# A change to a kernel

A Trainium2 kernel in Tile for eight cores. Each change is traced through the code before it is run; then its result is given, and at the end why.

## The inputs

From the reference program:

~~~python
D_MODEL = 1024
BATCH = 1
SEQ = 1024
DEPTH = 1
GRID_W = 64
CTX_LEN = 256
MIX_WIDTH = D_MODEL
ATTN_WIDTH = D_MODEL // 2
HEAD_DIM = 64
N_Q_HEADS = ATTN_WIDTH // HEAD_DIM
N_KV_HEADS = 2
GQA_GROUP = N_Q_HEADS // N_KV_HEADS
WINDOW = 128
BLOCK = 128
CONV_WIDTH_CH = MIX_WIDTH - ATTN_WIDTH
CONV_KERNEL = 31
FFN_HIDDEN = 2816
FFN_CONV = 3
ROPE_BASE = 10000.0
ROPE_AXIS_DIM = HEAD_DIM // 2
NORM_EPS = 1e-6
NEG_INF = -1e30
Q_COLS = N_Q_HEADS * HEAD_DIM
KV_COLS = N_KV_HEADS * HEAD_DIM
GLU_COLS = 2 * CONV_WIDTH_CH
IN_COLS = Q_COLS + 2 * KV_COLS + GLU_COLS
kernel_name = "hybrid_window_gqa_conformer_convffn_dit_layer"
_drawn_inputs = setup_float32
def setup_float32(seed: int = 0) -> dict:
    key = jax.random.key(0)
    ks = jax.random.split(key, 24)
    f32 = jnp.float32
    def nrm(k, shape, scale):
        return jax.random.normal(k, shape, f32) * scale
    L = DEPTH
    return {
        "x": nrm(ks[0], (BATCH, SEQ, D_MODEL), 1.0),
        "c": nrm(ks[1], (BATCH, D_MODEL), 1.0),
        "ctx": nrm(ks[2], (BATCH, CTX_LEN, D_MODEL), 1.0),
        "c_ctx": nrm(ks[3], (D_MODEL,), 1.0),
        "w_mod": nrm(ks[4], (L, D_MODEL, 6 * D_MODEL), 0.5 * D_MODEL ** -0.5),
        "b_mod": nrm(ks[5], (L, 6 * D_MODEL), 0.02),
        "norm_mix_w": 1.0 + nrm(ks[6], (L, D_MODEL), 0.02),
        "w_in": nrm(ks[7], (L, D_MODEL, IN_COLS), D_MODEL ** -0.5),
        "q_norm_w": 1.0 + nrm(ks[8], (L, HEAD_DIM), 0.02),
        "k_norm_w": 1.0 + nrm(ks[9], (L, HEAD_DIM), 0.02),
        "sink_logit": nrm(ks[10], (L, N_Q_HEADS), 0.5),
        "conv_w": nrm(ks[11], (L, CONV_KERNEL, CONV_WIDTH_CH), CONV_KERNEL ** -0.5),
        "conv_b": nrm(ks[12], (L, CONV_WIDTH_CH), 0.02),
        "conv_norm_w": 1.0 + nrm(ks[13], (L, CONV_WIDTH_CH), 0.02),
        "conv_norm_b": nrm(ks[14], (L, CONV_WIDTH_CH), 0.02),
        "w_out": nrm(ks[15], (L, MIX_WIDTH, D_MODEL), MIX_WIDTH ** -0.5),
        "norm_ffn_w": 1.0 + nrm(ks[16], (L, D_MODEL), 0.02),
        "w_up": nrm(ks[17], (L, D_MODEL, 2 * FFN_HIDDEN), D_MODEL ** -0.5),
        "ffn_conv_w": nrm(ks[18], (L, FFN_CONV, 2 * FFN_HIDDEN), FFN_CONV ** -0.5),
        "ffn_conv_b": nrm(ks[19], (L, 2 * FFN_HIDDEN), 0.02),
        "w_down": nrm(ks[20], (L, FFN_HIDDEN, D_MODEL), FFN_HIDDEN ** -0.5),
    }
def setup_float32(seed=0):
    import zlib
    import numpy as np
    out = dict(_drawn_inputs(seed))
    spreads = {}
    factors = {'ctx': 4.848,
     'b_mod': 2.882,
     'norm_mix_w': 8.0,
     'q_norm_w': 8.0,
     'k_norm_w': 8.0,
     'sink_logit': 8.0,
     'conv_b': 21.568,
     'conv_norm_w': 31.651,
     'conv_norm_b': 31.278,
     'norm_ffn_w': 8.0,
     'ffn_conv_b': 8.0}
    for name, (base, spread) in spreads.items():
        noise = np.random.default_rng([zlib.crc32(name.encode()), seed]).standard_normal(out[name].shape)
        drawn = base * np.exp(spread * noise) if base else spread * noise
        out[name] = jnp.asarray(drawn.astype(out[name].dtype))
    for name, factor in factors.items():
        out[name] = (out[name] * factor).astype(out[name].dtype)
    return out
def setup_inputs():
    return {k: jnp.asarray(v).astype(jnp.bfloat16) for k, v in setup_float32(0).items()}
~~~

## The kernel

This version passes the check below. Parts that the changes do not touch are left out, as marked.

~~~python
import numpy as np
import ml_dtypes
import concourse.bass as bass
from concourse import mybir
from concourse.libnrt import (
    PhysicalAddress,
    get_dma_mask_from_physical,
    logical_to_physical_core_id,
)
F32 = mybir.dt.float32
BF = mybir.dt.bfloat16
ACT = mybir.ActivationFunctionType
ALU = mybir.AluOpType
AX = mybir.AxisListType
POOL = mybir.EngineType.Pool
SPE = mybir.EngineType.SP
D = 1024
EPS = 1e-6
KC = 31
NARMS = 512
KVW = 258
CLAMP = 44.0
def input_shard_spec():
    return {
        "w_down": (None, "hbm", None),
        "x": (None, ("core_a", "core_b", "hbm"), None),
        "ctx": (None, ("core_a", "core_b", "hbm"), None),
    }
def _tables():
    inv = 10000.0 ** (-np.arange(0, 32, 2, dtype=np.float32) / 32.0)
    s = np.arange(1024)
    ang_r = (s // 64).astype(np.float32)[:, None] * inv
    ang_c = (s % 64).astype(np.float32)[:, None] * inv
    ang = np.concatenate([ang_r, ang_r, ang_c, ang_c], axis=-1)
    sgn = np.concatenate([-np.ones(16), np.ones(16)] * 2).astype(np.float32)
    pcf = np.concatenate([np.cos(ang), np.sin(ang) * sgn], 1).astype(np.float32).reshape(8, 128, 128)
    pcm = np.zeros((8, 128, 512), np.float32)
    q = np.arange(128)[:, None]
    k = np.arange(128)[None, :]
    for c in range(8):
        mp = np.where((k >= q) & (c != 0), 0.0, -1e30)
        mn = np.where((k <= q) & (c != 7), 0.0, -1e30)
        pcm[c] = np.concatenate([mp, mn, mp.T, mn.T], axis=1)
    return pcf, pcm.astype(ml_dtypes.bfloat16)
def _peer(arm, r):
    lg = arm.logical - arm.logical % 8 + r
    phys = logical_to_physical_core_id(lg, arm.node_id_4, trn_type="TRN2")
    return phys, PhysicalAddress.from_phys(phys, node_id=arm.node_id_4)
def _pick(mask, used, n):
    out = 0
    for i in range(16):
        b = 1 << i
        if mask & b and not used & b:
            out |= b
            n -= 1
            if n == 0:
                return out
    raise AssertionError("engines")
class _Ordered:
    def __init__(self, tc, eng):
        self._tc, self._eng = tc, eng
    def __getattr__(self, name):
        f = getattr(self._eng, name)
        def call(*a, **k):
            r = f(*a, **k)
            self._tc.keep_in_program_order(r)
            return r
        return call
def kernel(tc, ins, outs):
    nc = tc.nc
    V, S, T = _Ordered(tc, nc.vector), _Ordered(tc, nc.scalar), _Ordered(tc, nc.tensor)
    G, SY, SD = nc.gpsimd, _Ordered(tc, nc.sync), S
    out = outs[0]
    pcf_np, pcm_np = _tables()
    pcf_d = nc.inline_tensor(pcf_np, name="pcf")
    pcm_d = nc.inline_tensor(pcm_np, name="pcm")
    id_np = np.eye(128, dtype=np.float32)
    idb_d = nc.inline_tensor(id_np.astype(ml_dtypes.bfloat16), name="idb")
    dm_np = np.zeros((8, 8, 128), np.float32)
    for i in range(8):
        dm_np[i, i] = -1.0
    dm_d = nc.inline_tensor(dm_np.reshape(8, 1024).astype(ml_dtypes.bfloat16), name="dm")
    with tc.tile_pool(name="sb", bufs=1) as sb, tc.tile_pool(name="wk", bufs=2) as wk, tc.tile_pool(
        name="ps", bufs=5, space=bass.MemoryType.PSUM
    ) as ps, tc.tile_pool(name="pl", bufs=1, space=bass.MemoryType.PSUM) as pl:
        def bank(name, dt=F32):
            return ps.tile([128, 512 if dt == F32 else 1024], dt, name=name, tag="bank")
        def lbank(i, name, dt=F32):
            t = pl.tile([128, 512], F32, name=name, tag=f"L{i}")
            return t[:] if dt == F32 else t[:].bitcast(BF)
        def view(arena, kb, shape, dt=BF):
            n = int(np.prod(shape[1:])) * (2 if dt == F32 else 1)
            ap = arena[0 : shape[0], int(kb * 512) : int(kb * 512) + n]
            if dt == F32:
                ap = ap.bitcast(F32)
            if len(shape) == 2:
                return ap
            names = "abcd"[: len(shape) - 1]
            return ap.rearrange(
                f"p ({' '.join(names)}) -> p {' '.join(names)}", **{c: v for c, v in zip(names[1:], shape[2:])}
            )
        def after(inst, dep):
            tc.add_manual_dep(
                inst.ins,
                dep.ins.name,
                mybir.DependencyInfo(mybir.DependencyClass.Sync, mybir.DependencyReason.DATA),
                reason="order",
            )
        def t(shape, dt, name):
            return sb.tile(shape, dt, name=name)
# ... lines 111 to 123 left out
        PIECES = [(0, 256), (256, 512), (512, 768), (768, 1024)]
# ... lines 125 to 131 left out
        def warm2(n):
            w = bank("warm2")
            for _ in range(n):
                T.matmul(w[:], onesm[:], wsrc[:], start=True, stop=True)
        def warm(n):
            w = lbank(2, "warm")
            for _ in range(n):
                T.matmul(w, onesm[:], wsrc[:], start=True, stop=True)
        V.memset(halo[:], 0.0)
        V.memset(uhalo[:], 0.0)
# ... lines 142 to 144 left out
        with tc.collective(replica_groups=groups, shared_outs=shared, sems=13) as cc:
            s_mod1, s_mod2, s_ctx, s_kv, s_u0, s_u1, s_h2, s_pa, s_pb, *s_g = cc.sems
            pid = nc.sync.partition_id()
            par = nc.sync.snap(pid % 2)
            S.preload_act_table_set("natural_log_exp_and_others")
            w_mod = ins["w_mod"][0]
# ... lines 151 to 154 left out
            SD.dma_start(xr[:], ins["x"][0])
            idb = t([128, 128], BF, "idb_s")
            SD.dma_start(idb[:], idb_d[:])
            xc = t([32, D], BF, "xc")
            SD.dma_start(xc[:], ins["ctx"][0])
# ... lines 160 to 162 left out
            wm1 = view(ar_m1, 0, [128, 8, 256])
            SY.dma_start(wm1, w_mod[:, bass.ds(pid * 256, 256)].rearrange("(p k) n -> p k n", k=8))
            pcf = t([128, 128], F32, "pcf_s")
            SY.dma_start(pcf[:], pcf_d[bass.ds(pid, 1), :, :].rearrange("a p n -> p (a n)"))
            bm1 = t([1, 256], BF, "bm1")
            SY.dma_start(bm1[:], ins["b_mod"][:, bass.ds(pid * 256, 256)])
            vr = t([24, 128], BF, "vr")
            vr2 = t([88, 128], BF, "vr2")
            rows = lambda ap: ap.rearrange("(k c) -> k c", c=128)
            G.dma_start(vr[0:8, :], rows(ins["norm_mix_w"][0]))
            G.dma_start(vr[8:16, :], rows(ins["norm_ffn_w"][0]))
            G.dma_start(vr[16:20, :], rows(ins["conv_norm_w"][0]))
            G.dma_start(vr[20:24, :], rows(ins["conv_norm_b"][0]))
            w_in = ins["w_in"][0].rearrange("(k p) n -> p k n", p=128)
            winkv = view(ar_w1, 8, [128, 8, 256])
            SY.dma_start(winkv, w_in[:, :, 512:768])
            qkw = t([128, 2, 64], BF, "qkw")
            SY.dma_start(qkw[:, 0, :], ins["q_norm_w"][:].to_broadcast([128, 64]))
            SY.dma_start(qkw[:, 1, :], ins["k_norm_w"][:].to_broadcast([128, 64]))
            winq = view(ar_w1, 0, [128, 8, 512])
            win2 = view(ar_w2, 0, [128, 8, 1024])
            paced = []
            def glu_load(g, b):
                c0 = g * 512 + b * 256
                return SY.dma_start(win2[:, :, c0 : c0 + 256], w_in[:, :, 768 + c0 : 1024 + c0])
            wq = [SY.dma_start(winq[:, a:b, :], w_in[:, a:b, 0:512]) for a, b in ((0, 3), (3, 6), (6, 8))]
            gate_dma = wq[1]
            paced += wq + [glu_load(g, b) for b in range(2) for g in (1, 0)]
            pcm = t([128, 512], BF, "pcm_s")
            paced.append(SY.dma_start(pcm[:], pcm_d[bass.ds(pid, 1), :, :].rearrange("a p n -> p (a n)")))
            cb = t([128, 512], BF, "cb")
            G.memset(cb[:], 0.0)
            SY.dma_start(cb[0:1, :], ins["conv_b"][:])
            snk = t([128, 8], BF, "snk")
            SY.dma_start(snk[:], ins["sink_logit"][:].to_broadcast([128, 8]))
            dm = t([72, 8, 128], BF, "dm_s")
            SY.dma_start(dm[64:72, :, :], dm_d[:].rearrange("a (b c) -> a b c", c=128))
            wm2 = t([128, 8, 512], BF, "wm2")
            for a in range(2):
                wm2b = SY.dma_start(
                    wm2[:, 4 * a : 4 * a + 4, :],
                    w_mod[:, bass.ds(pid * 512 + 2048, 512)].rearrange("(p k) n -> p k n", k=8)[:, 4 * a : 4 * a + 4, :],
                )
                if a == 0:
                    paced.append(wm2b)
            bm2 = t([128, 512], BF, "bm2")
            G.memset(bm2[:], 0.0)
            SY.dma_start(bm2[0:1, :], ins["b_mod"][:, bass.ds(pid * 512 + 2048, 512)])
            for i in range(5, len(paced)):
                after(paced[i], paced[i - (3 if i < 7 else 2)])
            onesr = t([1, 128], BF, "onesr")
            V.memset(onesr[:], 1.0)
            epst = t([128, 1], F32, "epst")
            V.memset(epst[:], EPS)
            mhalf = t([128, 1], F32, "mhalf")
            G.memset(mhalf[:], -0.5)
            big = t([128, 1], F32, "big")
            V.memset(big[:], CLAMP)
            kTa = t([128, 2, 640], BF, "kTa")
            V.memset(kTa[64:128, :, :], 1.0)
            qTa = t([128, 8, 128], BF, "qTa")
            G.memset(qTa[64:128, :, :], 0.0)
            ones1 = t([128, 128], BF, "ones1")
            G.memset(ones1[:], 1.0)
            kvcs = t([32, KVW], BF, "kvcs")
            cw2 = t([128, 4, 2, 16], BF, "cw2")
            V.memset(cw2[64:128, :, :, 15], 0.0)
            U2 = t([128, 2, 4, 288], BF, "U2")
            G.memset(U2[:], 0.0)
            for a in (kvall[:, 2, :], kvcs[:]):
                V.memset(a[:, 192 : 192 + 66 : 65], 1.0)
            V.memset(h2o[:, :, 0:130:129], 0.0)
            def rsqrt(y, x):
                S.activation(y, x, ACT.Ln, bias=epst[0 : x.shape[0], :])
                S.activation(y, y, ACT.Exp, scale=-0.5)
            def sigm(y):
                S.activation(y, y, ACT.Exp, scale=-1.0, bias=big[:])
                S.activation(y, y, ACT.Ln, bias=1.0)
                S.activation(y, y, ACT.Exp, scale=-1.0)
            ce = t([128, 2, 8], F32, "ce")
            S.activation(ce[:], cvec[:], ACT.Relu, bias=big[:])
            sigm(ce[:])
            csl = t([128, 8, 2], BF, "csl")
            V.tensor_tensor(csl[:].rearrange("p k v -> p v k"), ce[:], cvec[:], ALU.mult)
            V.tensor_copy(idF[:], idb[:])
            warm(9)
            xh = view(ar_t, 0, [128, 8, 160], F32)
# ... lines 250 to 253 left out
            for k in range(8):
                T.transpose(pto[:, k * 128 : (k + 1) * 128], xr[:, k * 128 : (k + 1) * 128], idb[:])
            pm1 = bank("pm1")
            T.matmul(pm1[0:2, 0:256], onesr[:, 0:2], bm1[:], start=True, stop=False)
            for k in range(8):
                T.matmul(pm1[0:2, 0:256], csl[:, k, :], wm1[:, k, :], start=False, stop=(k == 7))
            mod1 = t([2, 256], F32, "mod1")
            ev = V.tensor_copy(mod1[:], pm1[0:2, 0:256])
# ... lines 262 to 266 left out
            for k in range(8):
                T.transpose(ptc[:, k * 32 : (k + 1) * 32], xc[:, k * 128 : (k + 1) * 128], idb[0:32, 0:32])
            pv = bank("pv", BF)
            T.transpose(pv[:, 0:124], cw_r[:], idb[0:124, 0:124])
            for s_ in range(2):
                for h in range(2):
                    V.tensor_scalar(
                        cw2[64 * s_ : 64 * s_ + 64, :, h, 0 : 16 - s_],
                        pv[64 * h : 64 * h + 64, 0:124].rearrange("p (t b) -> p b t", b=4)[:, :, s_::2],
                        0.5, None, ALU.mult,
                    )
            dg = view(ar_dg, 0, [128, 4, 32, 64])
            zero = G.to_reg(0.0)
            def build_dg(b):
                for p in (0, 64):
                    G.affine_select(
                        out=dg[p : p + 64, b, :, :],
                        in_=cw2[p : p + 64, b, :, :]
                        .rearrange("p h i -> p (h i)")
                        .unsqueeze(2)
                        .to_broadcast([64, 32, 64]),
                        compare_op=ALU.is_equal,
                        fill=zero,
                        base=0,
                        pattern=[[0, 32], [-1, 64]],
                        channel_multiplier=1,
                    )
            build_dg(0)
# ... lines 295 to 301 left out
            for k in range(8):
                T.matmul(pssx[:, 0:160], onesm[:], sqx[:, k, :], start=(k == 0), stop=(k == 7))
            T.transpose(pv[:, 128:152], vr[:], idb[0:24, 0:24])
            rsqrt(rsx[:], pssx[:, 0:160])
            qkwf = t([128, 2, 64], F32, "qkwf")
            V.tensor_copy(qkwf[:], qkw[:])
            tabs = t([128, 2, 2, 64], F32, "tabs")
            V.tensor_tensor(tabs[:, 0, :, :], pcf[:, 0:64].unsqueeze(1).to_broadcast([128, 2, 64]), qkwf[:], ALU.mult)
            sw = lambda ap: ap.rearrange("p g (a h j) -> p g a h j", a=2, h=2)
            sin5 = pcf[:, 64:128].rearrange("p (a h j) -> p a h j", a=2, h=2)
            for g in range(2):
                for h in range(2):
                    V.tensor_tensor(
                        sw(tabs[:, 1, :, :])[:, g, :, h, :], sin5[:, :, h, :], sw(qkwf[:])[:, g, :, 1 - h, :], ALU.mult
                    )
            V.tensor_tensor(xh[:, :, 0:128], pto3, rsx[:, 0:128].unsqueeze(1).to_broadcast([128, 8, 128]), ALU.mult)
            vec1 = t([128, 24], F32, "vec1")
            V.tensor_copy(vec1[:], pv[:, 128:152])
# ... lines 320 to 329 left out
            def ab1(v):
                V.scalar_tensor_tensor(
                    A1[:, v, :].rearrange("p (R b) -> p b R", b=2),
                    m1v[:, v, :, 4:8],
                    1.0,
                    nmw.rearrange("p (R b) -> p b R", b=2),
                    ALU.add,
                    ALU.mult,
                )
                V.tensor_copy(B1[:, v, :].rearrange("p (R b) -> p b R", b=2), m1v[:, v, :, 0:4])
            ab1(0)
            hT = t([128, 8, 160], BF, "hT")
            for k in range(8):
                a, b_ = A1[:, 0, k : k + 1], B1[:, 0, k : k + 1]
                if k % 2 == 0:
                    V.tensor_scalar(hT[:, k, 0:128], xh[:, k, 0:128], a, b_, ALU.mult, ALU.add)
                else:
                    S.activation(hT[:, k, 0:128], xh[:, k, 0:128], ACT.Identity, scale=a, bias=b_)
            ab1(1)
            V.tensor_tensor(xh[:, :, 128:160], ptc3, rsx[:, 128:160].unsqueeze(1).to_broadcast([128, 8, 32]), ALU.mult)
            xhc = xh[:, :, 128:160]
            V.tensor_tensor(xhc, xhc, A1[:, 1, :].unsqueeze(2).to_broadcast([128, 8, 32]), ALU.mult)
            V.tensor_tensor(hT[:, :, 128:160], xhc, B1[:, 1, :].unsqueeze(2).to_broadcast([128, 8, 32]), ALU.add)
            pkv = bank("pkv")
            for k in range(8):
# ... lines 355 to 438 left out
            def k_transpose(cs, name):
                p = bank(name, BF)
                n = len(cs)
                for i, c in enumerate(cs):
                    T.transpose(p[:, i * 128 : (i + 1) * 128], kvall[:, c, 0:128], idb[:])
                lo = cs[0] * 128
                return [(kTa[0:64, g, lo : lo + n * 128], p[64 * g : 64 * g + 64, 0 : n * 128]) for g in range(2)]
# ... lines 446 to 469 left out
            def u_edges(hf):
                bs = slice(2 * hf, 2 * hf + 2)
                V.tensor_copy(ued[:, 0, bs, 0:15], uT[:, bs, 0:15])
                r_ = V.tensor_copy(ued[:, 1, bs, 0:15], uT[:, bs, 113:128])
                send_u(hf)
                return r_
            def u_own(hf, h):
                for s_ in range(2):
                    S.activation(
                        U2[64 * s_ : 64 * s_ + 64, h, 2 * hf : 2 * hf + 2, 16 - s_ : 144 - s_],
                        uT[64 * h : 64 * h + 64, 2 * hf : 2 * hf + 2, :], ACT.Copy,
                    )
            def u_halo(hf):
                for h in range(2):
                    for s_ in range(2):
                        o_ = U2[64 * s_ : 64 * s_ + 64, h, 2 * hf : 2 * hf + 2, 1 - s_ : 287 - s_].rearrange(
                            "p b (e x) -> p b e x", e=2
                        )[:, :, :, 0:15]
                        i_ = uhalo[64 * h : 64 * h + 64, :, 2 * hf : 2 * hf + 2, 0:15].rearrange("p e b c -> p b e c")
                        if hf:
                            S.activation(o_, i_, ACT.Copy)
                        else:
                            V.tensor_copy(o_, i_)
            for b in range(4):
# ... lines 494 to 524 left out
                if b % 2:
# ... lines 526 to 538 left out
                    V.scalar_tensor_tensor(
# ... lines 540 to 542 left out
                        pga[:, 0:256].rearrange("p (b c) -> p b c", c=128),
                        ALU.add,
                        ALU.mult,
                    )
# ... lines 547 to 555 left out
            def mod2_mm():
                pm2 = lbank(2, "pm2")
                for b in range(4):
                    for k in range(8):
                        T.matmul(
                            pm2[:, b : b + 1], wm2[:, k, b * 128 : (b + 1) * 128], csl[:, k, 0:1],
                            start=(b + k == 0), stop=False, skip_group_check=True,
                        )
                    T.matmul(
                        pm2[:, b : b + 1], bm2[:, b * 128 : (b + 1) * 128], ones1[:, 0:1],
                        start=False, stop=True, skip_group_check=True,
                    )
                S.activation(mod2c[:], pm2[:, 0:4], ACT.Copy)
            mod2c = t([128, 4], F32, "mod2c")
            mod2 = t([4, 128], F32, "mod2")
            def send_mod2():
                pm2r = lbank(2, "pm2r")
                T.transpose(pm2r[0:4, 0:128], mod2c[:], idF[:])
                after(up0, S.activation(mod2[:], pm2r[0:4, 0:128], ACT.Copy))
                return cc.remote_dma_broadcast_einops(
                    mod2_all[:], mod2[:], remote_sem=s_mod2, repeat="R p c -> S (R p) c"
                )
            w_out = view(ar_wo, 0, [128, 8, D])
            w_out_d = ins["w_out"][0].rearrange("(k p) n -> p k n", p=128)
            for a in (2, 3, 0, 1):
                ld = SY.dma_start(w_out[:, 2 * a : 2 * a + 2, :], w_out_d[:, 2 * a : 2 * a + 2, :])
                if a == 2:
                    after(ld, ue)
# ... lines 584 to 586 left out
            def load_up(j0, j1, gv):
                return SY.dma_start(
                    wup[:, :, gv, j0 * 128 : j1 * 128] if j0 < 8 else wup2[:, :, gv, :],
                    w_up[:, :, bass.ds(par * 1408 + (2816 * gv + 128 * j0), 128 * (j1 - j0))],
                )
            fcw, fcb = ins["ffn_conv_w"][0], ins["ffn_conv_b"][0]
            def small(i):
                gv, tt = divmod(i, 4)
                src = fcb if tt == 3 else fcw[tt, :]
                SY.dma_start(
                    vr2[44 * gv + 11 * tt : 44 * gv + 11 * tt + 11, :],
                    src[bass.ds(par * 1408 + 2816 * gv, 1408)].rearrange("(k c) -> k c", c=128),
                )
            ns = 0
            for j0, j1 in ((0, 2), (2, 4), (4, 6), (6, 8), (8, 11)):
                for gv in range(2):
                    ld = load_up(j0, j1, gv)
                    up0 = ld if ns == 0 else up0
                    if ns < 8:
                        small(ns)
                    ns += 1
            pcs = [lbank(0, "pc0"), lbank(1, "pc1")]
            def conv_ops():
                for hf in range(2):
                    yield T.matmul(
                        pcs[hf][:, 0:256], ones1[:], cb[:, hf * 256 : hf * 256 + 256],
                        start=True, stop=False, skip_group_check=True,
                    )
                for b in range(4):
                    for h in range(2):
                        c0 = (b % 2) * 128 + 64 * h
                        for i in range(16):
                            yield T.matmul(
                                pcs[b // 2][:, c0 : c0 + 64],
                                U2[:, h, b, 1 + 2 * i : 129 + 2 * i],
                                dg[:, b, 16 * h + i, :],
                                start=False, stop=(i == 15), skip_group_check=True,
                            )
            conv = conv_ops()
            def conv_some(n):
                for _ in range(n):
                    if next(conv, None) is None:
                        return
            mx = t([128, 8], F32, "mx")
            mxb = t([128, 8], F32, "mxb")
            snk8 = t([128, 8], F32, "snk8")
            V.tensor_scalar(snk8[:], snk[:], 8.0, None, ALU.mult)
            m2 = t([128, 8], F32, "m2")
            mb = t([128, 128], BF, "mb")
# ... lines 636 to 639 left out
            mixT = view(ar_m1, 2, [128, 8, 128])
            pTt = t([128, 2, 5, 512], BF, "pTt")
            zz = view(ar_t, 5, [128, 4, 128], F32)
            ze = view(ar_t, 7, [128, 4, 128], F32)
            mv = t([128, 32], F32, "mv")
            g1T, B2, A2, g2T = (mv[:, 8 * i : 8 * i + 8] for i in range(4))
            def row_mm(h):
                g = h // 4
                sA = bank("sA")
                T.matmul(sA[:, 0:256], idb[:], pcm[:, 0:256], start=True, stop=False, skip_group_check=True)
                T.matmul(sA[:], qTa[:, h, :], kTa[:, g, 0:512], start=False, stop=True, skip_group_check=True)
                V.tensor_reduce(mx[:, h : h + 1], sA[:], AX.X, ALU.max)
            def row_mm2(g):
                sB = bank("sB")
                for i in range(4):
                    T.matmul(
                        sB[:, i * 128 : (i + 1) * 128], qTa[:, 4 * g + i, :], kTa[:, g, 512:640], start=True, stop=True
                    )
                V.tensor_reduce(mxb[:, 4 * g : 4 * g + 4], sB[:].rearrange("p (h c) -> p h c", c=128), AX.X, ALU.max)
                sl = slice(4 * g, 4 * g + 4)
                V.tensor_tensor(m2[:, sl], mx[:, sl], mxb[:, sl], ALU.max)
                V.tensor_tensor(mb[:, 64 + 4 * g : 68 + 4 * g], m2[:, sl], snk8[:, sl], ALU.max)
            def put_max(g):
                sl = slice(4 * g, 4 * g + 4)
                ptm = bank("ptm", BF)
                T.transpose(ptm[:, 0:128], mb[:], idb[:])
                V.tensor_tensor(
                    qTa[64:72, sl, :], ptm[64:72, 0:128].unsqueeze(1).to_broadcast([8, 4, 128]), dm[64:72, sl, :], ALU.mult
                )
                V.tensor_tensor(sd[:, sl], snk8[:, sl], mb[:, 64 + 4 * g : 68 + 4 * g], ALU.subtract)
            def scores_t(g, cs, nconv=0):
                for c in cs:
                    sT = bank("sT")
                    T.matmul(
                        sT[:], kTa[:, g, c * 128 : (c + 1) * 128], qTa[:, 4 * g : 4 * g + 4, :], start=True, stop=(c > 1)
                    )
                    if c < 2:
                        mT = pcm[:, 256 + 128 * c : 384 + 128 * c]
                        T.matmul(sT[:], idb[:], mT.unsqueeze(1).to_broadcast([128, 4, 128]), start=False, stop=True)
                    S.activation(pTt[:, g, c, :], sT[:], ACT.Exp, scale=0.125)
                    conv_some(nconv)
            def pv_mm(g):
                po = bank("po")
                pov = po[:, 0:260].rearrange("p (h j) -> p h j", j=65)
                for i in range(4):
                    for c in range(5):
                        T.matmul(
                            pov[:, i, :],
                            pTt[:, g, c, i * 128 : (i + 1) * 128],
                            kvall[:, c, 128 + 65 * g : 193 + 65 * g],
                            start=(c == 0),
                            stop=(c == 4),
                        )
                return pov
            def pv_norm(g, pov):
                den = wk.tile([128, 4], F32, name="den")
                V.tensor_tensor(den[:], pov[:, :, 64], es[:, 4 * g : 4 * g + 4], ALU.add)
                rec = wk.tile([128, 4], F32, name="rec")
                V.reciprocal(rec[:], den[:])
                V.tensor_tensor(
                    atn[:, 4 * g : 4 * g + 4, :], pov[:, :, 0:64], rec[:].unsqueeze(2).to_broadcast([128, 4, 64]), ALU.mult
                )
            row_mm(0)
            row_mm(1)
            u_halo(0)
            row_mm(2)
            row_mm(3)
            row_mm2(0)
            conv_some(40)
            row_mm(4)
            u_halo(1)
            conv_some(14)
            put_max(0)
            row_mm(5)
            mod2_mm()
            row_mm(6)
            row_mm(7)
            inc2 = send_mod2()
            row_mm2(1)
            for c, n in enumerate((8, 8, 8, 8, 8)):
                scores_t(0, (c,))
                conv_some(n)
                if c == 3:
                    put_max(1)
            S.activation(es[:], sd[:], ACT.Exp, scale=0.125)
            bst = t([128, 2, 6], F32, "bst")
            bag = t([128, 2], F32, "bag")
            lr = t([128, 1], F32, "lr")
            cn = t([128, 512], BF, "cn")
            def cn_half(hf):
                V.tensor_scalar(
                    cn[:, hf * 256 : hf * 256 + 256], pcs[hf][:, 0:256], bag[:, 0:1], lr[:], ALU.subtract, ALU.mult
                )
            def cn_t(hf):
                p = lbank(hf, "ptn", BF)
                for b in range(2):
                    T.transpose(p[:, b * 128 : (b + 1) * 128], cn[:, (2 * hf + b) * 128 : (2 * hf + b + 1) * 128], idb[:])
                for b in range(2):
                    bb = 2 * hf + b
                    S.activation(
                        mixT[:, 4 + bb, :], p[:, b * 128 : b * 128 + 128], ACT.Silu,
                        scale=lnw[:, bb : bb + 1], bias=lnb[:, bb : bb + 1],
                    )
            def at_t(g):
                for b in (2 * g, 2 * g + 1):
                    T.transpose(pta[:, b * 128 : (b + 1) * 128], af[:, b * 128 : (b + 1) * 128], idb[:])
                V.tensor_copy(
                    mixT[:, 2 * g : 2 * g + 2, :], pta[:, 256 * g : 256 * g + 256].rearrange("p (b q) -> p b q", q=128)
                )
            scores_t(1, (0,))
            conv_some(12)
            scores_t(1, (1,))
            V.bn_stats(bst[:, 0, :], pcs[0][:, 0:256])
            conv_some(10)
            po0 = pv_mm(0)
            pv_norm(0, po0)
            scores_t(1, (2,))
            conv_some(1000)
            V.bn_stats(bst[:, 1, :], pcs[1][:, 0:256])
            V.bn_aggr(bag[:], bst[:])
            G.tensor_scalar(lr[:], bag[:, 1:2], EPS, None, ALU.add)
            G.tensor_tensor(lr[:], lr[:], mhalf[:], ALU.pow)
            scores_t(1, (3,))
            cc.wait_inc(s_mod2, inc2, acquire=[mod2_all[:]])
            pm2t = lbank(2, "pm2t")
            T.transpose(pm2t[:, 0:32], mod2_all[:], idF[0:32, 0:32])
            V.tensor_copy(mv[:], pm2t[:, 0:32])
            scores_t(1, (4,))
            S.preload_act_table_set("silu_and_others")
            af = atn[:].rearrange("p h j -> p (h j)")
            pta = bank("pta", BF)
            at_t(0)
            po1 = pv_mm(1)
            cn_half(0)
            cn_t(0)
            cn_half(1)
            cn_t(1)
            S.preload_act_table_set("natural_log_exp_and_others")
            pv_norm(1, po1)
            pms = [lbank(2, "pmx0"), bank("pmx1"), bank("pmx2"), bank("pmx3")]
            def wo_mm(d, ks, first, last):
                o = pms[d % 4][:, (d // 4) * 128 : (d // 4) * 128 + 128]
                for k in ks:
                    T.matmul(
                        o, w_out[:, k, d * 128 : (d + 1) * 128], mixT[:, k, :],
                        start=(first and d < 4 and k == ks[0]), stop=(last and k == ks[-1]), skip_group_check=True,
                    )
                return o
            for d in range(8):
                wo_mm(d, (0, 1), True, False)
            at_t(1)
            for d in range(8):
                wo_mm(d, (4, 5), False, False)
            V.scalar_tensor_tensor(A2, A2, 1.0, nfw, ALU.add, ALU.mult)
            g2h = t([128, 8], BF, "g2h")
            V.tensor_copy(g2h[:], g2T)
            dgg = view(ar_dg, 16, [128, 8, 128])
            G.affine_select(
                out=dgg, in_=g2h[:].unsqueeze(2).to_broadcast([128, 8, 128]), compare_op=ALU.is_equal, fill=zero,
                base=0, pattern=[[0, 8], [-1, 128]], channel_multiplier=1,
            )
            B2f = view(ar_dg, 18, [128, 8, 128])
            G.tensor_copy(B2f, B2.unsqueeze(2).to_broadcast([128, 8, 128]))
            x2T = view(ar_t, 0, [128, 8, 128])
            xn = view(ar_t, 2, [128, 8, 128])
            sq = view(ar_t, 9, [128, 8, 128])
            pss = lbank(0, "pss")
            for d in range(8):
                o = wo_mm(d, (2, 3, 6, 7), False, True)
                V.scalar_tensor_tensor(x2T[:, d, :], o, g1T[:, d : d + 1], xTr[:, d, :], ALU.mult, ALU.add)
                S.activation(sq[:, d, :], x2T[:, d, :], ACT.Square)
                if d >= 3:
                    T.matmul(pss[:, 0:128], onesm[:], sq[:, d - 3, :], start=(d == 3), stop=False)
            for d in range(5, 8):
                T.matmul(pss[:, 0:128], onesm[:], sq[:, d, :], start=False, stop=(d == 7))
            ptr = bank("ptr", BF)
            for k in range(8):
                T.transpose(ptr[:, k * 128 : (k + 1) * 128], x2T[:, k, :], idb[:])
            g2b = view(ar_m1, 0, [128, 1024])
            pg2 = [lbank(1, "pg20"), lbank(2, "pg21")]
            for n in range(2):
                T.matmul(pg2[n], ones1[:], dgg[:, 4 * n : 4 * n + 4, :], start=True, stop=True)
            warm2(4)
            r2 = t([128, 128], F32, "r2")
            r2b = t([128, 128], BF, "r2b")
            for k in range(8):
                V.tensor_scalar(xn[:, k, :], x2T[:, k, :], A2[:, k : k + 1], None, ALU.mult)
            S.activation(r2[:], pss[:, 0:128], ACT.Ln, bias=epst[:])
            S.activation(r2b[:], r2[:], ACT.Exp, scale=-0.5)
            xm = view(ar_t, 5, [128, 8, 128])
            for hf in range(2):
                sl = slice(4 * hf, 4 * hf + 4)
                V.tensor_tensor(xm[:, sl, :], xn[:, sl, :], r2b[:].unsqueeze(1).to_broadcast([128, 4, 128]), ALU.mult)
                if hf == 0:
                    V.tensor_tensor(h2o[:, 0:3, 1:129], xm[:, 0:3, :], B2f[:, 0:3, :], ALU.add)
            V.tensor_tensor(h2o[:, 4:7, 1:129], xm[:, 4:7, :], B2f[:, 4:7, :], ALU.add)
            for k in (3, 7):
                S.activation(h2o[:, k, 1:129], xm[:, k, :], ACT.Identity, bias=B2[:, k : k + 1])
            S.preload_act_table_set("silu_and_others")
            edge = t([128, 2, 8], BF, "edge")
            V.tensor_copy(edge[:, 0, :], h2o[:, :, 1])
            ed = V.tensor_copy(edge[:, 1, :], h2o[:, :, 128])
            x2r = t([128, 1024], F32, "x2r")
            V.tensor_copy(x2r[:], ptr[:])
            for n in range(2):
                S.activation(g2b[:, n * 512 : (n + 1) * 512], pg2[n], ACT.Copy)
            for arm in tc.SwitchCoreId([POOL], n=NARMS):
# ... lines 847 to 849 left out
                cc.remote_dma(
                    h2p, h2o, remote_sem=s_h2, pid=pa_.pnc, routing_id=pa_.rid,
                    dma_engine_mask=get_dma_mask_from_physical(me, ph),
                )
                tr, used = [], 0
                for e, tgt in ((0, r - 1), (1, r + 1)):
                    if not 0 <= tgt < 8:
                        continue
                    for dst, slot in ((tgt, 1 - e), (tgt ^ 1, 3 - e)):
# ... lines 859 to 861 left out
                        tr.append(
                            bass.RemoteDMATransfer(
                                srcs=[bass.Src(edge[:, e, :])],
                                dsts=[bass.Dst(halo[:, slot, :], rid=dpa.rid, pnc=dpa.pnc, write_sem=s_h2.sem)],
                                dma_engine_mask=m,
                                alu_op=0,
# ... lines 868 to 877 left out
            for j0, j1 in ((0, 3), (3, 6), (6, 9), (9, 11)):
                after(SY.dma_start(wdn[:, j0:j1, :], w_dn[:, j0:j1, :]), hc)
            for j in range(11):
                G.tensor_tensor(wdn[:, j, 256:1024], wdn[:, j, 256:1024], g2b[:, 256:1024], ALU.mult)
            def wu(j, gv, k):
                return wup[:, k, gv, j * 128 : (j + 1) * 128] if j < 8 else wup2[:, k, gv, (j - 8) * 128 : (j - 7) * 128]
            EARLY = [(0, 0), (0, 1), (1, 0), (1, 1), (2, 0)]
            pus = {}
# ... lines 886 to 890 left out
            pv3 = lbank(0, "pv3", BF)
            T.transpose(pv3[:, 0:88], vr2[:], idb[0:88, 0:88])
            vec = t([128, 88], F32, "vec")
            S.activation(vec[:], pv3[:, 0:88], ACT.Copy)
            act = view(ar_dg, 22, [128, 11, 2, 128])
            prev = None
            def gate(p):
                sg_ = wk.tile([128, 2, 128], BF, name="sg")
                S.activation(sg_[:], p[1], ACT.Silu)
                return lambda: V.tensor_tensor(act[:, p[0], :, :], sg_[:], p[2], ALU.mult)
            for j in range(11):
                t3s, fin = [], None
                for gv in range(2):
                    if (j, gv) in pus:
# ... lines 905 to 909 left out
                        puv = pu[:, 0:260].rearrange("p (s c) -> p s c", c=130)
                    else:
                        pu = bank("pu")
                        puv = pu[:, 0:260].rearrange("p (s c) -> p s c", c=130)
                        for k in range(8):
                            T.matmul(puv, wu(j, gv, k), h2[:, :, k, :], start=(k == 0), stop=(k == 7))
                    base = 44 * gv + j
                    wt = lambda tp: vec[:, base + 11 * tp : base + 11 * tp + 1]
                    o = 5 * (j % 3) + 2.5 * gv
                    t1 = view(ar_wo, o, [128, 2, 128], F32)
                    S.activation(t1, puv[:, :, 1:129], ACT.Identity, scale=wt(1), bias=wt(3))
                    if gv == 0 and prev:
                        fin = gate(prev)
                    t2 = view(ar_wo, o + 1, [128, 2, 128], F32)
                    V.scalar_tensor_tensor(t2, puv[:, :, 0:128], wt(0), t1, ALU.mult, ALU.add)
                    if gv == 0 and fin:
                        fin()
                    t3 = view(ar_wo, o + 2, [128, 2, 128])
                    V.scalar_tensor_tensor(t3, puv[:, :, 2:130], wt(2), t2, ALU.mult, ALU.add)
                    t3s.append(t3)
                prev = (j, *t3s)
# ... lines 931 to 934 left out
            def down(o, j, sg, c0, c1):
                T.matmul(o, act[:, j, sg, :], wdn[:, j, c0:c1], start=(j == 0), stop=(j == 10))
            def partner(n, pd, sem):
                if n == 0:
                    V.tensor_tensor(prt[:, 0, 0:256], pd[:, 0:256], g2b[:, 0:256], ALU.mult)
                    S.activation(prt[:, 0, 256:512], pd[:, 256:512], ACT.Copy)
                else:
                    V.tensor_copy(prt[:, 1, 0:256], pd[:, 0:256])
                    S.activation(prt[:, 1, 256:512], pd[:, 256:512], ACT.Copy)
# ... lines 944 to 952 left out
            def own_pre(i, pd):
                c0, c1 = PIECES[i]
                V.tensor_tensor(yx[:, c0:c1], pd[:, 0 : c1 - c0], g2b[:, c0:c1], ALU.mult)
# ... lines 956 to 998 left out
~~~

## The check

Each version is built for the chip and then run in the instruction-level simulator with its race detector on. The run must end, and the outputs must be finite and agree with the reference within bounds. A version can fail by a data race, a semaphore race, a deadlock, NaN or inf, wrong values, a read of memory that it has not written, or a refusal by the build. The simulator fills memory that was never written with NaN and refuses most reads of bytes that still belong to an earlier tile. Tile gives a tile its slot at its first write; tiles of one tag take their slots in the order in which the code first writes them, while other ready work may be reordered; a deadlock over slots is found when the kernel is built.

## Change 1, to the kernel above

~~~diff
--- before.py
+++ after.py
@@ -34,14 +34,17 @@
     ang = np.concatenate([ang_r, ang_r, ang_c, ang_c], axis=-1)
     sgn = np.concatenate([-np.ones(16), np.ones(16)] * 2).astype(np.float32)
     pcf = np.concatenate([np.cos(ang), np.sin(ang) * sgn], 1).astype(np.float32).reshape(8, 128, 128)
-    pcm = np.zeros((8, 128, 512), np.float32)
+    pcm = np.zeros((8, 128, 256), np.float32)
     q = np.arange(128)[:, None]
     k = np.arange(128)[None, :]
     for c in range(8):
         mp = np.where((k >= q) & (c != 0), 0.0, -1e30)
         mn = np.where((k <= q) & (c != 7), 0.0, -1e30)
-        pcm[c] = np.concatenate([mp, mn, mp.T, mn.T], axis=1)
-    return pcf, pcm.astype(ml_dtypes.bfloat16)
+        pcm[c] = np.concatenate([mp, mn], axis=1)
+    edge = np.zeros((8, 2, 640), np.float32)
+    edge[0, :, 0:128] = -1e30
+    edge[7, :, 128:256] = -1e30
+    return pcf, pcm.astype(ml_dtypes.bfloat16), edge.reshape(8, 1280).astype(ml_dtypes.bfloat16)
 def _peer(arm, r):
     lg = arm.logical - arm.logical % 8 + r
     phys = logical_to_physical_core_id(lg, arm.node_id_4, trn_type="TRN2")
@@ -69,10 +72,12 @@
 def kernel(tc, ins, outs):
     nc = tc.nc
     V, S, T = _Ordered(tc, nc.vector), _Ordered(tc, nc.scalar), _Ordered(tc, nc.tensor)
+    GO = _Ordered(tc, nc.gpsimd)
     G, SY, SD = nc.gpsimd, _Ordered(tc, nc.sync), S
     out = outs[0]
-    pcf_np, pcm_np = _tables()
+    pcf_np, pcm_np, edge_np = _tables()
     pcf_d = nc.inline_tensor(pcf_np, name="pcf")
+    edge_d = nc.inline_tensor(edge_np, name="edges")
     pcm_d = nc.inline_tensor(pcm_np, name="pcm")
     id_np = np.eye(128, dtype=np.float32)
     idb_d = nc.inline_tensor(id_np.astype(ml_dtypes.bfloat16), name="idb")
@@ -188,7 +193,9 @@
             wq = [SY.dma_start(winq[:, a:b, :], w_in[:, a:b, 0:512]) for a, b in ((0, 3), (3, 6), (6, 8))]
             gate_dma = wq[1]
             paced += wq + [glu_load(g, b) for b in range(2) for g in (1, 0)]
-            pcm = t([128, 512], BF, "pcm_s")
+            kTa = t([128, 2, 640], BF, "kTa")
+            V.memset(kTa[64:128, :, :], 1.0)
+            pcm = t([128, 256], BF, "pcm_s")
             paced.append(SY.dma_start(pcm[:], pcm_d[bass.ds(pid, 1), :, :].rearrange("a p n -> p (a n)")))
             cb = t([128, 512], BF, "cb")
             G.memset(cb[:], 0.0)
@@ -197,6 +204,9 @@
             SY.dma_start(snk[:], ins["sink_logit"][:].to_broadcast([128, 8]))
             dm = t([72, 8, 128], BF, "dm_s")
             SY.dma_start(dm[64:72, :, :], dm_d[:].rearrange("a (b c) -> a b c", c=128))
+            SY.dma_start(
+                kTa[96:97, :, :], edge_d[bass.ds(pid, 1), :].rearrange("a (g c) -> a g c", g=2)
+            )
             wm2 = t([128, 8, 512], BF, "wm2")
             for a in range(2):
                 wm2b = SY.dma_start(
@@ -218,10 +228,9 @@
             G.memset(mhalf[:], -0.5)
             big = t([128, 1], F32, "big")
             V.memset(big[:], CLAMP)
-            kTa = t([128, 2, 640], BF, "kTa")
-            V.memset(kTa[64:128, :, :], 1.0)
             qTa = t([128, 8, 128], BF, "qTa")
             G.memset(qTa[64:128, :, :], 0.0)
+            G.memset(qTa[96:97, :, :], 1.0)
             ones1 = t([128, 128], BF, "ones1")
             G.memset(ones1[:], 1.0)
             kvcs = t([32, KVW], BF, "kvcs")
@@ -671,12 +680,15 @@
                 for c in cs:
                     sT = bank("sT")
                     T.matmul(
-                        sT[:], kTa[:, g, c * 128 : (c + 1) * 128], qTa[:, 4 * g : 4 * g + 4, :], start=True, stop=(c > 1)
-                    )
+                        sT[:], kTa[:, g, c * 128 : (c + 1) * 128], qTa[:, 4 * g : 4 * g + 4, :], start=True, stop=True
+                    )
+                    S.activation(pTt[:, g, c, :], sT[:], ACT.Exp, scale=0.125)
                     if c < 2:
-                        mT = pcm[:, 256 + 128 * c : 384 + 128 * c]
-                        T.matmul(sT[:], idb[:], mT.unsqueeze(1).to_broadcast([128, 4, 128]), start=False, stop=True)
-                    S.activation(pTt[:, g, c, :], sT[:], ACT.Exp, scale=0.125)
+                        pb = pTt[:, g, c, :].rearrange("p (h q) -> p h q", q=128)
+                        GO.affine_select(
+                            out=pb, in_=pb, compare_op=ALU.is_ge, fill=zero, base=0,
+                            pattern=[[0, 4], [-1 if c == 0 else 1, 128]], channel_multiplier=1 if c == 0 else -1,
+                        )
                     conv_some(nconv)
             def pv_mm(g):
                 po = bank("po")
@@ -716,7 +728,7 @@
             row_mm(7)
             inc2 = send_mod2()
             row_mm2(1)
-            for c, n in enumerate((8, 8, 8, 8, 8)):
+            for c, n in enumerate((10, 10, 10, 10, 10)):
                 scores_t(0, (c,))
                 conv_some(n)
                 if c == 3:
@@ -748,17 +760,16 @@
                 )
             scores_t(1, (0,))
             conv_some(12)
+            V.bn_stats(bst[:, 0, :], pcs[0][:, 0:256])
             scores_t(1, (1,))
-            V.bn_stats(bst[:, 0, :], pcs[0][:, 0:256])
-            conv_some(10)
-            po0 = pv_mm(0)
-            pv_norm(0, po0)
-            scores_t(1, (2,))
             conv_some(1000)
             V.bn_stats(bst[:, 1, :], pcs[1][:, 0:256])
             V.bn_aggr(bag[:], bst[:])
-            G.tensor_scalar(lr[:], bag[:, 1:2], EPS, None, ALU.add)
-            G.tensor_tensor(lr[:], lr[:], mhalf[:], ALU.pow)
+            GO.tensor_scalar(lr[:], bag[:, 1:2], EPS, None, ALU.add)
+            GO.tensor_tensor(lr[:], lr[:], mhalf[:], ALU.pow)
+            scores_t(1, (2,))
+            po0 = pv_mm(0)
+            pv_norm(0, po0)
             scores_t(1, (3,))
             cc.wait_inc(s_mod2, inc2, acquire=[mod2_all[:]])
             pm2t = lbank(2, "pm2t")
@@ -769,9 +780,9 @@
             af = atn[:].rearrange("p h j -> p (h j)")
             pta = bank("pta", BF)
             at_t(0)
-            po1 = pv_mm(1)
             cn_half(0)
             cn_t(0)
+            po1 = pv_mm(1)
             cn_half(1)
             cn_t(1)
             S.preload_act_table_set("natural_log_exp_and_others")
@@ -794,12 +805,12 @@
             g2h = t([128, 8], BF, "g2h")
             V.tensor_copy(g2h[:], g2T)
             dgg = view(ar_dg, 16, [128, 8, 128])
-            G.affine_select(
+            GO.affine_select(
                 out=dgg, in_=g2h[:].unsqueeze(2).to_broadcast([128, 8, 128]), compare_op=ALU.is_equal, fill=zero,
                 base=0, pattern=[[0, 8], [-1, 128]], channel_multiplier=1,
             )
             B2f = view(ar_dg, 18, [128, 8, 128])
-            G.tensor_copy(B2f, B2.unsqueeze(2).to_broadcast([128, 8, 128]))
+            GO.tensor_copy(B2f, B2.unsqueeze(2).to_broadcast([128, 8, 128]))
             x2T = view(ar_t, 0, [128, 8, 128])
             xn = view(ar_t, 2, [128, 8, 128])
             sq = view(ar_t, 9, [128, 8, 128])
~~~

### Trace

1. Hunks in order.
- `_tables`: `pcm` shrinks to 256 columns (`mp`, `mn`). A new table `edge` [8, 2, 640] holds -1e30 at keys 0:128 for core 0 and at keys 128:256 for core 7.
- `GO` is an ordered wrapper on GpSimd; `edge_d` is a new inline tensor.
- `kTa` and its `V.memset(kTa[64:128], 1.0)` move earlier; `pcm` becomes [128, 256].
- A new DMA writes `kTa[96:97]` from `edge_d`.
- A new `G.memset(qTa[96:97], 1.0)` follows.
- `scores_t`: the mask matmul goes, `stop=True` always, `Exp` runs on unmasked scores, then an in-place `GO.affine_select` on `pTt[:, g, c, :]` for c < 2.
- `conv_some` counts go from 8 to 10 in the first loop.
- `bn_stats` of `pcs[0]`, `conv_some(1000)`, the `lr` ops and `pv_mm(0)` are reordered.
- `pv_mm(1)` moves after `cn_t(0)`.
- `dgg` and `B2f` use `GO`.

2. `pcm` readers. `row_mm` reads `pcm[:, 0:256]`, within the new shape. The only printed read of columns 256:512 was `mT`, which is removed. The DMA source is [1, 128, 256] rearranged to [128, 256], matching the tile.

3. The edge row. `kTa[96:97, :, :]` is [1, 2, 640] bf16; the source `a (g c) -> a g c` with g=2 over 1280 gives [1, 2, 640]. The memset of rows 64:128 is written before the DMA, which explains the move of `kTa`, and Tile tracks that write-after-write. `qTa[96:97]` gets 0.0, then 1.0, both on partition 96, which is core 6's. `put_max` writes only `qTa[64:72]` and `k_transpose` only `kTa[0:64]`, so row 96 survives. Contraction row 96 adds 1.0 × edge[key]: -1e30 on block 0 for core 0 and block 1 for core 7, else 0. In `row_mm` on core 0 those columns sum to about -2e30, finite in fp32. In `scores_t`, exp(0.125 × -1e30) is 0. The edge blocks are masked as before.

4. Does `bn_stats(bst[:, 0, :], pcs[0][:, 0:256])` come after all writes to `pcs[0]`? `conv_ops` yields 2 bias matmuls, then 32 per b; b = 0, 1 go to `pcs[0]`, so it is complete after 2 + 64 = 66 yields. Before the read: 40 + 14 + 5×10 + 12 = 116. Total is 2 + 128 = 130; `conv_some(1000)` drains the last 14 before the `pcs[1]` read. `u_halo(1)` precedes yield 41, and b = 2 starts at yield 67. Both reads see finished sums.

5. Slots of tag "bank", bufs 5. After the reorder: `sT`(1,2), `po0`, `sT`(1,3), `sT`(1,4), `pta`, `po1`, `pmx1..3`. Each `sT` is freed by its `Exp`, `po0` by `pv_norm(0)`. `pta` lives until `at_t(1)`, `po1` until `pv_norm(1)`, which is written before `pms`. At most `pta`, `po1` and three `pmx` are live: five, with `po1` released without needing any of them. No slot cycle forms.

6. The ordered GpSimd queue: selects (0,0), (0,1), (1,0), (1,1), the two `lr` ops, `dgg`, `B2f`. Each select waits on an `Exp` written before it. `lr` waits on `bn_aggr`, which waits on conv matmuls written before `pv_mm(0)`. `pv_mm(0)` needs selects of g=0, `pv_mm(1)` those of g=1, all earlier in the queue. `dgg` needs `mv`, written earlier on VectorE. Program order is a valid order for every wait. `pTt` is SBUF, so the select is legal for GpSimd.

7. Select predicate. In `sT` the partition is the key k and the inner column is the query q. For c=0: value = k − q, kept where ≥ 0, the same as `mp` (`k >= q`). For c=1: value = q − k ≥ 0, the same as `mn` (`k <= q`). The [0, 4] step repeats over the four heads. The rest is filled with `zero`. The masks match.

8. What now reaches `Exp`? `put_max` puts −mb[q, h] into the contraction through `dm`, so `sT[k, (h, q)]` = q·k − mb[q, h]. `mb` is the maximum of `mx`, `mxb` and `snk8`, and `mx` comes from `sA`, which carries `pcm`. So `mb` is the maximum over allowed keys only. Previously the masked positions had -1e30 added before `Exp` and gave 0. Now they hold q·k − mb, which is positive wherever a masked key scores above every allowed key. Can 0.125 × (q·k − mb) pass 88.7, where fp32 and bf16 overflow?

9. Sizes. `q_norm_w` and `k_norm_w` are about 8. Assuming the unit-RMS norm the names imply (those lines are left out), |q| = |k| = 8 × 8 = 64, RoPE keeps the norm, and q·k has a spread of 64 × 64 / 8 = 512 raw, 64 after the 0.125 scale. Each query on an interior core has 513 allowed keys (128 own, 129 across the two neighbours, 256 context) and 127 masked keys. The allowed maximum sits near 3σ, about 190, with its own spread of about 0.37σ. Overflow needs a masked score above that maximum plus 88.7/64 = 1.39σ, near 4.4σ. The normal tail there is about 5e-6; the bounded cosine of 64 dimensions thins it several times, and the spread of the maximum thickens it again, leaving roughly 2e-6 to 5e-6 per pair.

10. Pair count. Interior cores have 128 queries × 8 heads × 127 masked keys = 130,048 pairs; cores 0 and 7 have half, since the edge row covers one block. The total is 7 × 130,048 ≈ 910,000. The expected number of overflows is about 2 to 5, so at least one is likely. Each writes inf into `pTt` at the `S.activation(..., ACT.Exp, scale=0.125)` line, for c = 0 or 1.

11. Does the inf travel? The select replaces the value and does not multiply it, so a masked inf becomes 0 before `pv_mm` reads it, Tile ordering select before matmul. Allowed positions keep an argument near or below 0, apart from bf16 rounding of `mb` (up to 4 raw near 1500, 0.5 scaled). The final outputs would therefore be finite. The inf still exists in the activation's output and in the select's input between those two instructions, which is an inf on the way.

12. `pv_mm(1)` now sits between `cn_t(0)` and `cn_half(1)`; it reads `pTt[:, 1]` and `kvall`, both written earlier, and writes its own bank. own_fin, partner and send_u are partly left out and untouched by the diff.

13. Weighing. Steps 2 to 7 and 12 close: shapes, conv counts, slots, queue order and mask geometry hold. The one fault is in steps 8 to 11: the unmasked `Exp` against a maximum over allowed keys only, with scores scaled up by the factor-8 norm weights, likely overflows in a few positions. It depends on data, not on schedule. A pass needs either no overflow in these inputs or a check that looks only at outputs, where the select's zero fill would close it. The forecast is a non-finite value in `pTt` during `scores_t`.

Verdict before the run: it produces NaN or inf (chance of passing: 40 in 100).

### Result

The version produced NaN or inf.

~~~text
concourse.bass_interp.WorkerFailure: Worker process crashed during simulation: 5 (exit code 1)
Worker 5 raised bass_rust.NonfiniteError: dt.float32@sT_3784_set:[[512, 128], [1, 512]]_acted has 2 nonfinite elements, 0.0030517578125%
~~~

## Trying a fix

Steps 8 to 10 found it. Worker 5 reports `sT_3784_set` "acted": 2 nonfinite of 128 × 512 elements, 0.00305%, in the `Exp` no longer masked beforehand. The repair must bound masked scores before `Exp`; a post-`Exp` cure comes too late, and a maximum over masked keys could underflow allowed weights.

~~~diff
--- before.py
+++ after.py
@@ -683,4 +683,6 @@
                         sT[:], kTa[:, g, c * 128 : (c + 1) * 128], qTa[:, 4 * g : 4 * g + 4, :], start=True, stop=True
                     )
+                    if c < 2:
+                        V.tensor_scalar(sT[:], sT[:], 600.0, None, ALU.min)
                     S.activation(pTt[:, g, c, :], sT[:], ACT.Exp, scale=0.125)
                     if c < 2:
~~~

With raw scores capped at 600, `Exp` sees at most 75 and gives about 3.7e32, finite in bf16; the select then writes zero. Allowed scores lie at or a few units above zero, so the cap leaves them alone, and -1e30 stays. The in-place fp32 write uses the same bank, and VectorE waits only on matmuls written earlier. Left are a race or wrong values that this stop hid, such as the two overlapping `qTa` memsets on GpSimd. Chance of passing: 82 in 100.

The patched version passed the check.

The run confirms that capping the score tiles of c < 2 at 600 removes the inf and leaves outputs within bounds; the patched version was not run on a chip. The patch removes the inf itself and keeps the change; the select already overwrites those masked positions, so the cap changes no value that `pv_mm` reads. It adds four VectorE passes, for which `Exp` must wait. "Allowed scores lie at or a few units above zero" is false: most lie below. The overlapping GpSimd memsets of `qTa` remain, and the patched version passed with them.

## Why change 1 failed

The deciding rule comes from the message: a non-finite activation result stops the run, even where a later instruction overwrites it. Before the change the same `Exp` was protected by `T.matmul(sT[:], idb[:], mT.unsqueeze(1)..., start=False, stop=True)`, which added -1e30 to the masked scores first.

On a chip only the checker objects: the `GO.affine_select` with `fill=zero` overwrites those masked positions before `pv_mm` reads `pTt` (not run).

The trace in hindsight. Steps 8 to 11 decided it. One statement in step 3 is false: the two writes of `qTa[96:97]` are not both core 6's. In a Pool compute instruction the Q7 cores are counted from the operand's start partition, so `G.memset(qTa[64:128, :, :], 0.0)` reaches partition 96 through core 2 and `G.memset(qTa[96:97, :, :], 1.0)` through core 0. Their order does not follow from a shared core. This did not decide the run. The counts hold: 66, 116 and 130 yields, 127 masked keys per query and 130,048 pairs on an interior core. Step 9 rested on left-out norm lines and a guessed tail rate. Step 10's total of 2 to 5 overflows cannot be confirmed: one activation alone held 2 and the run stopped there. The result settles step 13's doubt: the check inspects the activation's result, not only outputs. The patched version keeps the edge row, the selects and the reordering, and it passed, which supports the closures of steps 2 to 7 and 12 in the simulator, apart from step 3's core. No second fault showed.

To carry over. When a softmax mask moves from before `Exp` to after it, check which keys the subtracted maximum covers, and estimate from the input scales whether a masked score can exceed it by 88.7 after scaling. This simulator stops on the inf in the activation's result even if the next instruction overwrites it. A cap on the scores before `Exp`, well above every allowed score and below the point where `Exp` overflows, closes the gap without moving the mask back.
